# A change to a kernel

A Trainium2 kernel in Tile. Each change is traced through the code before it is run; then its result is given, and at the end why.

## The inputs

From the reference program:

~~~python
D_MODEL = 1024
BATCH = 1
SEQ = 2048
DEPTH = 2
EPS = 1e-6
D_LRU = 384
LRU_HEADS = 6
LRU_HEAD_DIM = D_LRU // LRU_HEADS
CONV_WIDTH = 4
LRU_C = 8.0
MLA_HEADS = 6
QK_NOPE_DIM = 64
QK_ROPE_DIM = 32
V_HEAD_DIM = 64
D_MLA = MLA_HEADS * V_HEAD_DIM
Q_LORA_RANK = 384
KV_LORA_RANK = 256
ROPE_BASE = 10000.0
Q_BLOCK = 128
POOL_WINDOWS = (2, 4, 8, 16)
POOL_GROUP_DIM = 64
D_POOL = POOL_GROUP_DIM * len(POOL_WINDOWS)
D_MIX = D_LRU + D_MLA + D_POOL
IN_SIZES = (D_LRU, D_LRU, Q_LORA_RANK, KV_LORA_RANK, QK_ROPE_DIM, D_MLA, D_POOL, D_POOL)
D_IN = sum(IN_SIZES)
kernel_name = "hybrid_lru_mla_pool_trunk"
_drawn_inputs = setup_inputs
def setup_inputs(seed: int = 0) -> dict:
    key = jax.random.key(seed)
    ks = jax.random.split(key, 20)
    def nrm(k, shape, scale):
        return scale * jax.random.normal(k, shape, jnp.float32)
    u = jax.random.uniform(ks[9], (DEPTH, D_LRU), jnp.float32, minval=0.9, maxval=0.999)
    s = u ** (1.0 / LRU_C)
    lru_lambda = jnp.log(s) - jnp.log1p(-s)
    return {
        "x": nrm(ks[0], (BATCH, SEQ, D_MODEL), 1.0),
        "norm_g": 1.0 + nrm(ks[1], (DEPTH, D_MODEL), 0.02),
        "w_in": nrm(ks[2], (DEPTH, D_MODEL, D_IN), D_MODEL ** -0.5),
        "conv_w": nrm(ks[3], (DEPTH, CONV_WIDTH, D_LRU), CONV_WIDTH ** -0.5),
        "conv_b": nrm(ks[4], (DEPTH, D_LRU), 0.01),
        "w_rg": nrm(ks[5], (DEPTH, LRU_HEADS, LRU_HEAD_DIM, LRU_HEAD_DIM), LRU_HEAD_DIM ** -0.5),
        "b_rg": nrm(ks[6], (DEPTH, D_LRU), 0.01),
        "w_ig": nrm(ks[7], (DEPTH, LRU_HEADS, LRU_HEAD_DIM, LRU_HEAD_DIM), LRU_HEAD_DIM ** -0.5),
        "b_ig": nrm(ks[8], (DEPTH, D_LRU), 0.01),
        "lru_lambda": lru_lambda,
        "q_norm_g": 1.0 + nrm(ks[10], (DEPTH, Q_LORA_RANK), 0.02),
        "w_uq": nrm(ks[11], (DEPTH, Q_LORA_RANK, MLA_HEADS * (QK_NOPE_DIM + QK_ROPE_DIM)), Q_LORA_RANK ** -0.5),
        "kv_norm_g": 1.0 + nrm(ks[12], (DEPTH, KV_LORA_RANK), 0.02),
        "w_ukv": nrm(ks[13], (DEPTH, KV_LORA_RANK, MLA_HEADS * (QK_NOPE_DIM + V_HEAD_DIM)), KV_LORA_RANK ** -0.5),
        "w_pool": nrm(ks[14], (DEPTH, len(POOL_WINDOWS), POOL_GROUP_DIM, POOL_GROUP_DIM), POOL_GROUP_DIM ** -0.5),
        "pool_scale": 1.0 + nrm(ks[15], (DEPTH, D_POOL), 0.1),
        "w_out": nrm(ks[16], (DEPTH, D_MIX, D_MODEL), D_MIX ** -0.5),
        "final_norm_g": 1.0 + nrm(ks[17], (D_MODEL,), 0.02),
    }
def setup_inputs(seed=0):
    import zlib
    import numpy as np
    out = dict(_drawn_inputs(seed))
    spreads = {}
    factors = {'norm_g': 3.911,
     'b_rg': 8.0,
     'b_ig': 8.0,
     'q_norm_g': 8.0,
     'kv_norm_g': 8.0,
     'final_norm_g': 2.876}
    for name, (base, spread) in spreads.items():
        noise = np.random.default_rng([zlib.crc32(name.encode()), seed]).standard_normal(out[name].shape)
        drawn = base * np.exp(spread * noise) if base else spread * noise
        out[name] = __import__('jax').numpy.asarray(drawn.astype(out[name].dtype))
    for name, factor in factors.items():
        out[name] = (out[name] * factor).astype(out[name].dtype)
    return out
~~~

## The kernel

This version passes the check below. Parts that the changes do not touch are left out, as marked.

~~~python
import numpy as np
import concourse.bacc as bacc
import concourse.bass as bass
import concourse.tile as tile
from concourse import mybir
from concourse.bass_utils import run_bass_kernel_spmd
F32 = mybir.dt.float32
F32R = mybir.dt.float32r
F16 = mybir.dt.float16
BF16 = mybir.dt.bfloat16
I32 = mybir.dt.int32
AF = mybir.ActivationFunctionType
ALU = mybir.AluOpType
AX = mybir.AxisListType
PSUM = bass.MemoryType.PSUM
DRAM = bass.MemoryType.DRAM
L = 2
D = 1024
S = 2048
C = 512
NC = S // C
KD = D // 128
EPS = 1e-6
LN64 = float(np.log(64.0))
QK_SCALE = float(96.0 ** -0.5)
NZW = 6
RATES = (6, 5, 5)
WARM = 34
PT = 4
YG = 4
NL = 17
HL = 1
QE = 2
MP = (2, 2, 2, 2)
UL = 3
FINE = 2
BANKS = {"mm": 3, "ax": 2, "sm": 1, "po": 1, "su": 1}
PAR = {}
NPAR = 0
# ... lines 40 to 42 left out
RUNITS = [((p, c), (p, c + 1)) for p in range(3) for c in range(0, NC, 2)]
MAGIC = float(0x5F3759DF)
VH = 129
VW = 6 * VH
QB = 129
def body(nc, tc, a, ctx):
    pool = lambda name, side, **kw: tc.tile_pool(name=name, bufs=1, side=side, reuse_waits="tile", **kw)
    cst = ctx.enter_context(pool("cst", "left"))
    big = ctx.enter_context(pool("big", "left"))
    zwp = ctx.enter_context(pool("zwp", "left"))
    tp = ctx.enter_context(pool("tp", "left"))
    psum = ctx.enter_context(tc.tile_pool(name="psum", bufs=1, space=PSUM))
    dram = ctx.enter_context(tc.tile_pool(name="dram", bufs=1, space=DRAM))
    zwt = [zwp.tile([128, 8 * VW], F16, name=f"zw{i}") for i in range(2)]
    def T(name, dt=F32):
        return tp.tile([128, 512], dt, tag="t", bufs=7, name=name)
    def PS(tag, name):
        return psum.tile([128, 512], F32, tag=tag, bufs=BANKS[tag], name=name)
    def dbg(key, shape):
        if key in a:
            return a[key]
        return dram.tile(shape, F32, name=key)
    idb = cst.tile([128, 128], BF16, name="idb")
    mkk = cst.tile([128, 128], BF16, name="mkk")
    mkq = cst.tile([128, 512], BF16, name="mkq")
    on22 = cst.tile([128, 128], F32R, name="on22")
    ones = on22[:].bitcast(F32)
    idt = cst.tile([128, 128], F32, name="idt")
    junk = cst.tile([128, 512], BF16, name="junk")
    tiny = cst.tile([128, 2], F32, name="tiny")
    nm = cst.tile([128, 32], F16, name="nm")
    gp = cst.tile([128, L, 3, 4], F32, name="gp")
    par = cst.tile([128, NPAR], F32, name="par")
    gs = cst.tile([128, L, KD], F32, name="gs")
    hsc = cst.tile([128, L, 2], F32, name="hsc")
    hinv = cst.tile([128, L], F32, name="hinv")
    gsq = cst.tile([128, L], F32, name="gsq")
    def view(name, *shape):
        o, n = PAR[name]
        v = par[:, o : o + n]
        if len(shape) == 2:
            return v.rearrange("p (a b) -> p a b", a=shape[0])
        if len(shape) == 3:
            return v.rearrange("p (a b c) -> p a b c", a=shape[0], b=shape[1])
        return v
# ... lines 88 to 96 left out
    def masks():
        idf = T("idf")
        nc.sync.dma_start(idf[:, 0:384], a["masks"])
        nc.vector.tensor_copy(idb[:], idf[:, 0:128])
        nc.vector.tensor_copy(mkq[:, 384:512], idf[:, 128:256])
        nc.vector.tensor_copy(mkk[:], idf[:, 256:384])
# ... lines 103 to 128 left out
    def step(item):
        try:
            item[0] = clock[0] + max(1, next(item[1]))
        except StopIteration:
            side.remove(item)
    def spawn(gen):
        item = [clock[0], gen]
        side.append(item)
        step(item)
    def tick():
        clock[0] += 1
        for item in list(side):
            if item[0] <= clock[0]:
                step(item)
    fine = []
    def between():
        if fine and next(fine[0], None) is None:
            fine.pop(0)
    def pow2(ss, out):
        hb = tp.tile([128, 2], I32, tag="p2h", bufs=4, name="hb")
        o = out.bitcast(I32)
        if ss.shape[1] > 1:
            nc.vector.tensor_reduce(out[:, 0:1], ss, AX.X, ALU.add)
            ss = out[:, 0:1]
        nc.vector.tensor_scalar(o[:, 0:1], ss.bitcast(I32), 24, None, ALU.logical_shift_right)
        nc.vector.tensor_scalar(hb[:, 0:1], o[:, 0:1], -1.0, 203.0, ALU.mult, ALU.add)
        nc.vector.tensor_scalar(hb[:, 1:2], o[:, 0:1], 51.0, None, ALU.add)
        nc.vector.tensor_scalar(o, hb[:], 23, None, ALU.logical_shift_left)
    def gains():
        ps = PS("sm", "pp")
        for l in range(L):
            nc.scalar.activation(junk[:, 0:KD], ng[:, l, :], AF.Square, accum_out=gsq[:, l : l + 1])
        nc.tensor.matmul(ps[:, 0:L], ones, gsq[:], start=True, stop=True)
        for l in range(L):
            pow2(ps[:, l : l + 1], hsc[:, l, :])
            nc.vector.tensor_scalar(gs[:, l, :], ng[:, l, :], hsc[:, l, 0:1], 2.0 ** -4, ALU.mult, ALU.mult)
            nc.vector.tensor_scalar(hinv[:, l : l + 1], hsc[:, l, 1:2], 2.0 ** 4, None, ALU.mult)
    def small(name, n=2, dt=F32, bufs=4):
        return cst.tile([128, n], dt, tag=name, bufs=bufs, name=name)
    def prep(srcs, gains, outs, sc, tag="sm", done=None):
        raws = []
        ssq = tp.tile([128, 8], F32, tag="ssq", bufs=4, name="ssq")
        for src in srcs:
            kp, n = src.shape[1], src.shape[2]
            raw = T("raw")
            r = raw[:, 0 : kp * n].rearrange("p (k n) -> p k n", k=kp)
            nc.sync.dma_start(r, src)
            raws.append((raw, r, kp, n))
        yield 1
        for i, (raw, r, kp, n) in enumerate(raws):
            if gains is not None:
                nc.gpsimd.tensor_tensor(r, r, gains[i].unsqueeze(2).broadcast_to([128, kp, n]), ALU.mult)
            nc.scalar.activation(
                junk[:, 0 : kp * n], raw[:, 0 : kp * n], AF.Square, accum_out=ssq[:, i : i + 1]
            )
        yield 1
        ps = PS(tag, "pp")
        n = len(raws)
        nc.tensor.matmul(ps[:, 0:n], ones, ssq[:, 0:n], start=True, stop=True)
        pow2(ps[:, 0:n], sc)
        for (raw, r, kp, n), (hi, lo) in zip(raws, outs):
            nc.scalar.activation(hi, r, AF.Copy, scale=sc[:, 0:1])
            nc.vector.scalar_tensor_tensor(lo, r, sc[:, 0:1], hi, ALU.mult, ALU.subtract)
        if done is not None:
            done()
    def halve(acc, hi, lo):
        nc.scalar.activation(hi, acc, AF.Copy)
        nc.vector.tensor_tensor(lo, acc, hi.bitcast(F32), ALU.subtract)
        return hi, lo
    def colsum(ps, parts):
        for n, x in enumerate(parts):
            nc.tensor.matmul(ps, on22[:], x, start=n == 0, stop=n == 1)
    def rsqrt_compact(psrc, n, post):
        tr = T("tr")
        w = psrc.shape[1]
        nc.vector.transpose(tr[:, 0:w], psrc)
        v = tp.tile([128, w // 32], F32, tag="rv", bufs=3, name="rv")
        y = tp.tile([128, w // 32], F32, tag="ry", bufs=8, name="ry")
        t = tp.tile([128, w // 32], F32, tag="rt", bufs=3, name="rt")
        nc.vector.tensor_scalar(
            v[:], tr[:, 0:w].rearrange("p (b j) -> p b j", j=32)[:, :, 0], 1.0 / n, EPS, ALU.mult, ALU.add
        )
        nc.vector.tensor_scalar(t[:].bitcast(I32), v[:].bitcast(I32), 1, None, ALU.logical_shift_right)
        nc.vector.tensor_scalar(
            y[:].bitcast(I32), t[:].bitcast(I32), -1.0, MAGIC, ALU.mult, ALU.add
        )
        for i in range(3):
            nc.vector.tensor_tensor(t[:], y[:], y[:], ALU.mult)
            nc.vector.scalar_tensor_tensor(t[:], t[:], -0.5, v[:], ALU.mult, ALU.mult)
            nc.vector.scalar_tensor_tensor(y[:], t[:], 1.5, y[:], ALU.add, ALU.mult)
        if post != 1.0:
            nc.vector.tensor_scalar(y[:], y[:], post, None, ALU.mult)
        return y
    def rows(name, n, bufs):
        return tp.tile([128, n], F32, tag=name, bufs=bufs, name=name)
# ... lines 224 to 236 left out
    def spread(y, rb):
        nc.vector.transpose(
            rb.rearrange("p (b j) -> p b j", j=32), y[:].unsqueeze(2).broadcast_to([128, y.shape[1], 32])
        )
    ydr = [dbg(f"y{l}", [KD, 128, S]) for l in range(L)]
    sgd = [dbg(f"sg{l}", [3, 128, S]) for l in range(L)]
    krd = [dram.tile([NC, 32, 2, C], F16, name=f"kr{l}") for l in range(L)]
    wodr = [dram.tile([2, KD, 128, 2, 512], F16, name=f"wo{l}") for l in range(L)]
    xdr = [dbg(f"x{l}", [S, D]) for l in range(L)]
    PASSES = ((0, 0), (0, 1), (1, 0))
    CS = [slice(c * C, (c + 1) * C) for c in range(NC)]
    swap = [(i + 16) % 32 for i in range(32)]
    def piece(c, i):
        r = c * C + 128 * (i // 2)
        return slice(r, r + 128), slice(512 * (i % 2), 512 * (i % 2) + 512)
    def layer_start(l, rinv):
        zt = pool("zt", "right")
        st = {"l": l, "zw": {}, "zt": zt, "zp": zt.__enter__(), "x": a["x"] if l == 0 else xdr[l - 1]}
        hab = [big.tile([128, 2, KD, S // 2], F16, tag=t, name="h" + t) for t in "AB"]
        st["h"] = lambda i, k, c: hab[c // 2][:, i, k, C * (c % 2) : C * (c % 2) + C]
        def LT(name, dt=F32):
            return st["zp"].tile([128, 528], dt, tag="l", bufs=NL, name=name)
        st["LT"] = LT
        def hstage(c, pace, room=None):
            xs = []
            for i in range(8):
                xk = LT("xk")[:, 0:C] if room is None else room[i]
                r, f = piece(c, i)
                nc.sync.dma_start(xk, st["x"][r, f])
                xs.append(xk)
            if pace and room is None:
                yield 1
            if l == 0:
                ss = rows("ss", 8, 2)
                for i, x in enumerate(xs):
                    nc.scalar.activation(junk[:], x, AF.Square, accum_out=ss[:, i : i + 1])
                    if pace and i == 3 and c and room is None:
                        yield 1
                y = rsqrt_rows(ss[:])
            else:
                y = rinv[c]
            for i, x in enumerate(xs):
                w = y[:, i // 2 : i // 2 + 1]
                if i % 2:
                    nc.scalar.activation(x, x, AF.Copy, scale=w)
                else:
                    nc.vector.tensor_scalar(x, x, w, None, ALU.mult)
            for k in range(KD):
                ps = PS(("po", "su")[k % 2], "ht")
                for t in range(4):
                    nc.tensor.transpose(
                        ps[:, 128 * t : 128 * t + 128], xs[2 * t + k // 4][:, 128 * (k % 4) : 128 * (k % 4) + 128], idt[:]
                    )
                hi, lo, g = st["h"](0, k, c), st["h"](1, k, c), gs[:, l, k : k + 1]
                nc.scalar.activation(hi, ps[:], AF.Copy, scale=g)
                nc.vector.scalar_tensor_tensor(lo, ps[:], g, hi, ALU.mult, ALU.subtract)
                if pace and k % 2:
                    yield 1
        st["hstage"] = hstage
        return st
    ZSETS = ((0, 3, 15, 16, 17), (1, 4, 11, 13), (2, 5, 12, 14), (6, 7), (8, 9, 10))
    ZORDER = tuple(m for z in ZSETS for m in z)
    def zweight(st, m, tag="sm"):
        l = st["l"]
        x = ZORDER.index(m) % NZW
        w = zwt[x // 3][:, 2048 * (x % 3) : 2048 * (x % 3) + 2048].rearrange("p (i k n) -> p i k n", i=2, k=KD)
        sc = small("zsc", 4, bufs=16)
        st["zw"][m] = (w, sc)
        def done():
            nc.vector.tensor_tensor(sc[:, 2:3], sc[:, 1:2], hinv[:, l : l + 1], ALU.mult)
            nc.vector.tensor_scalar(sc[:, 3:4], sc[:, 2:3], 0.5, None, ALU.mult)
        ks = (slice(0, 4), slice(4, 8))
        return prep(
            [a["win"][l, m, :, k, :] for k in ks],
            None,
            [(w[:, 0, k, :], w[:, 1, k, :]) for k in ks],
            sc[:, 0:2],
            done=done,
            tag=tag,
        )
    zbank = [0]
    def zgroup(st, m, c, few):
        w, sc = st["zw"][m]
        zbank[0] += 1
        ps = PS("mm" if few else ("mm", "mm", "po", "mm", "su")[zbank[0] % 5], "zps")
        n = 0
        for k in range(KD):
            for i, j in PASSES:
                nc.tensor.matmul(
                    ps[:], w[:, i, k, :], st["h"](j, k, c), start=n == 0, stop=n == 3 * KD - 1
                )
                n += 1
            if k % FINE == FINE - 1:
                between()
        return ps, sc
    def layer(st):
        l = st["l"]
        last = l + 1 == L
        LT = st["LT"]
        mlq = pool("mlq", "left")
        mq = mlq.__enter__()
        mlk = pool("mlk", "left")
        mp = mlk.__enter__()
        lsa = mq.tile([128, 11, 528], F32, tag="cqh", name="lsa")
        lsb = mp.tile([128, 7, 528], F32, tag="ckh", name="lsb")
        ssy = cst.tile([128, NC, KD], F32, tag="ssy", bufs=2, name="ssy")
        def emit_y(y, k, c):
            nc.sync.dma_start(ydr[l][k, :, CS[c]], y)
            nc.scalar.activation(junk[:], y, AF.Square, accum_out=ssy[:, c, k : k + 1])
        groups = []
        for z in ZSETS:
            groups += [(m, c) for c in range(NC) for m in z]
            if z == (6, 7):
                groups.append(("kr", 0))
        uses = {m: [g for g, (n, _) in enumerate(groups) if n == m] for m in ZORDER}
        begin = {}
        for p in range(len(ZORDER)):
            m = ZORDER[p]
            if m in st["zw"]:
                continue
            free = uses[ZORDER[p - NZW]][-1] + 1 if p >= NZW else 0
            begin.setdefault(max(free, uses[m][0] - 6), []).append(m)
        gws = []
        def lru_weights():
            for j in range(3):
                gr = T("gr")
                g3 = gr[:, 0:256].rearrange("p (g m) -> p g m", g=2)
                nc.sync.dma_start(g3, a["wg"][l, j])
                gw = mq.tile([128, 2, 2, 128], F32R, tag="wq", bufs=3, name="gw")
                nc.scalar.activation(gw[:, 0], g3, AF.Copy)
                nc.vector.tensor_tensor(gw[:, 1], g3, gw[:, 0].bitcast(F32), ALU.subtract)
                gws.append(gw)
        def parted(x):
            xs = LT("xa", F32R)[:, 0:C], LT("xb", F32R)[:, 0:C]
            for t, h, o in ((xs[0], slice(0, 64), slice(64, 128)), (xs[1], slice(64, 128), slice(0, 64))):
                nc.scalar.activation(t[h], x[h], AF.Copy)
                nc.vector.tensor_tensor(t[o], x[h], t[h].bitcast(F32), ALU.subtract)
            return xs
        halo = cst.tile([128, 3, 4], F32, tag="halo", bufs=1, name="halo")
        nc.vector.memset(halo[:], 0.0)
        def scratch(c, n):
            x = 6 * (c % 2) + n
            return lsa[:, x, 0:C] if x < 11 else lsb[:, x - 11, 0:C]
# ... lines 380 to 407 left out
        def lru_out(j, c, ps, sc):
            sg = scratch(c, 5)
            nc.scalar.activation(sg, ps[:], AF.Tanh, scale=sc[:, 3:4])
            nc.vector.scalar_tensor_tensor(sg, sg, 1.0, ps[:], ALU.add, ALU.mult)
            yield YG + 1
            tr, ti, tt, hsn = (scratch(c, n) for n in (1, 2, 3, 4))
            nc.vector.scalar_tensor_tensor(ti, tr, 0.5, ti, ALU.mult, ALU.mult)
            nc.vector.tensor_tensor_scan(hsn, tt, ti, halo[:, j, 3:4], ALU.mult, ALU.add)
            nc.vector.tensor_copy(halo[:, j, 3:4], hsn[:, C - 1 : C])
            nc.vector.scalar_tensor_tensor(sg, sg, sc[:, 3:4], hsn, ALU.mult, ALU.mult)
            emit_y(sg, j, c)
        pws = {}
        H = 15
        def pool_weights(j):
            gr = T("gr")
            nc.sync.dma_start(gr[:, 0:128], a["wp"][l, j])
            pw = LT("pw", F32R)[:, 0:256].rearrange("p (i m) -> p i m", i=2)
            nc.scalar.activation(pw[:, 0], gr[:, 0:128], AF.Copy)
            nc.vector.tensor_tensor(pw[:, 1], gr[:, 0:128], pw[:, 0].bitcast(F32), ALU.subtract)
            prev = tp.tile([128, 16], F32, tag="phalo", bufs=2, name="prev")
            nc.vector.memset(prev[:], 0.0)
            pws[j] = (pw, prev)
        pg_ = {}
        def pool_in(j, c, ps, sc):
# ... lines 432 to 456 left out
            pg = PS("ax", "pg")
            for n, (i, q) in enumerate(PASSES):
                nc.tensor.matmul(pg[:], pw[:, i, :], (xh, xl)[q][:, 0:C], start=n == 0, stop=n == 2)
            sg, yf, done = pg_[j, c]
            nc.vector.scalar_tensor_tensor(sg, sg, yf[:, 0:1], pg[:], ALU.mult, ALU.mult)
            emit_y(sg, 6 + j, c)
        def pool_gate(j, c, ps, sc):
            sg = LT("sg")[:, 0:C]
            nc.scalar.activation(sg, ps[:], AF.Tanh, scale=sc[:, 3:4])
            nc.vector.scalar_tensor_tensor(sg, sg, 1.0, ps[:], ALU.add, ALU.mult)
            yf = small("yf", 1, bufs=4)
            nc.vector.tensor_tensor(yf[:], sc[:, 3:4], pscl[:, l, j : j + 1], ALU.mult)
            pg_[j, c] = (sg, yf, None)
            return
            yield
        hats = {}
        lat = {}
        def latent(kind, i, c, ps, sc):
            n = 2 if kind == "k" else 3
            if kind not in hats:
                nm = "ckh" if kind == "k" else "cqh"
                hats[kind] = (mp if kind == "k" else mq).tile([128, 2, n, S], F16, tag=nm, name=nm)
            hat = hats[kind]
            raw = LT("raw")[:, 0:C]
            nc.scalar.activation(raw, ps[:], AF.Copy, scale=sc[:, 2:3])
            if i == 0:
                lat[kind, c] = ([], LT("acc")[:, 0:C])
                nc.scalar.activation(lat[kind, c][1], raw, AF.Square)
            else:
                sq = LT("sq")[:, 0:C]
                nc.scalar.activation(sq, raw, AF.Square)
                nc.vector.tensor_tensor(lat[kind, c][1], lat[kind, c][1], sq, ALU.add)
            raws, acc = lat[kind, c]
            raws.append(raw)
            if i < n - 1:
                return
            parts = halve(acc, LT("sqh", F32R)[:, 0:C], LT("sql", F32R)[:, 0:C])
            yield 2
            pn = PS("sm", "pn")
            colsum(pn[:], parts)
            y = rsqrt_compact(pn[:], 128 * n, 512.0)
            rb = acc
            spread(y, rb)
            for i, r in enumerate(raws):
                nc.vector.tensor_tensor(r, r, rb, ALU.mult)
                nc.scalar.activation(hat[:, 0, i, CS[c]], r, AF.Copy)
                nc.vector.tensor_tensor(hat[:, 1, i, CS[c]], r, hat[:, 0, i, CS[c]], ALU.subtract)
                yield 1
            lat[kind, c] = "done"
        wr = mp.tile([128, 2, KD, 32], F16, tag="wr", name="wr")
        krt = mp.tile([128, 2, 512], F16, tag="krt", name="krt")
        def krope():
            ps = PS("ax", "krp")
            n = 0
            for k in range(KD):
                for i, j in PASSES:
                    for c in range(NC):
                        nc.tensor.matmul(
                            ps[32 * c : 32 * c + 32, :],
                            wr[:, i, k, :],
                            st["h"](j, k, c),
                            start=n == 0,
                            stop=n == 3 * KD - 1,
                            tile_position=(0, 32 * c),
                        )
                    n += 1
            kr, ksw = LT("kr")[:, 0:C], LT("ksw")[:, 0:C]
            ct, sn = LT("ct")[:, 0:C], LT("sn")[:, 0:C]
            nc.sync.dma_start(ct, a["cosk"])
            nc.sync.dma_start(sn, a["sink"])
            nc.scalar.activation(kr, ps[:], AF.Copy, scale=sig[:, 3:4])
            nc.vector.stream_shuffle(ksw, kr, mask=swap)
            nc.gpsimd.tensor_tensor(kr, kr, ct, ALU.mult)
            nc.gpsimd.tensor_tensor(ksw, ksw, sn, ALU.mult)
            nc.vector.tensor_tensor(kr, kr, ksw, ALU.add)
            nc.scalar.activation(krt[:, 0, :], kr, AF.Copy)
            nc.vector.tensor_tensor(krt[:, 1, :], kr, krt[:, 0, :], ALU.subtract)
            nc.sync.dma_start(krd[l].rearrange("c r i x -> (c r) i x"), krt[:])
        wk = mp.tile([128, 2, 2, 384], F16, name="wk")
        wv = mp.tile([128, 2, 2, 384], F16, name="wv")
        wq = []
        ksc, vsc, qsc, rsc = (small(n, 2, bufs=2) for n in ("ksc", "vsc", "qsc", "rsc"))
        sig = small("sig", 6, bufs=2)
        gbf = small("gbf", 3, bufs=2)
        def key_weights():
            yield from prep(
                [a["wukv"][l, :, i : i + 1, 0:384] for i in range(2)],
                [kg[:, l, i : i + 1] for i in range(2)],
                [(wk[:, 0, i : i + 1, :], wk[:, 1, i : i + 1, :]) for i in range(2)],
                ksc[:],
            )
            yield 1
            yield from prep([a["wkr"][l]], None, [(wr[:, 0], wr[:, 1])], rsc[:])
            nc.vector.tensor_scalar(rsc[:, 0:1], rsc[:, 0:1], hsc[:, l, 0:1], 2.0 ** -14, ALU.mult, ALU.mult)
            nc.vector.tensor_scalar(rsc[:, 1:2], rsc[:, 1:2], hsc[:, l, 1:2], 2.0 ** 14, ALU.mult, ALU.mult)
            nc.vector.tensor_scalar(sig[:, 0:1], ksc[:, 0:1], 0.25, None, ALU.mult)
            nc.vector.scalar_tensor_tensor(sig[:, 0:1], rsc[:, 0:1], 0.125, sig[:, 0:1], ALU.mult, ALU.min)
            nc.vector.tensor_scalar(sig[:, 1:2], ksc[:, 1:2], 4.0, None, ALU.mult)
            nc.vector.scalar_tensor_tensor(sig[:, 1:2], rsc[:, 1:2], 8.0, sig[:, 1:2], ALU.mult, ALU.max)
            nc.vector.scalar_tensor_tensor(sig[:, 2:3], ksc[:, 1:2], 2.0 ** -9, sig[:, 0:1], ALU.mult, ALU.mult)
            nc.vector.scalar_tensor_tensor(sig[:, 3:4], rsc[:, 1:2], 2.0 ** -10, sig[:, 0:1], ALU.mult, ALU.mult)
        def value_weights():
            yield from prep(
                [a["wukv"][l, :, i : i + 1, 384:768] for i in range(2)],
                [kg[:, l, i : i + 1] for i in range(2)],
                [(wv[:, 0, i : i + 1, :], wv[:, 1, i : i + 1, :]) for i in range(2)],
                vsc[:],
            )
            nc.vector.tensor_scalar(gbf[:], gbf[:], 4.0, vsc[:, 1:2], ALU.mult, ALU.mult)
        def query_weights():
            ks = (slice(0, 2), slice(2, 3))
            for _ in range(3):
                wq.append(mq.tile([128, 2, 3, 192], F16, tag="wq", bufs=3, name="wq"))
            yield from prep(
                [a["wuq"][l, p, :, k, :] for p in range(3) for k in ks],
                [qg[:, l, k] for p in range(3) for k in ks],
                [(wq[p][:, 0, k, :], wq[p][:, 1, k, :]) for p in range(3) for k in ks],
                qsc[:],
            )
            nc.vector.scalar_tensor_tensor(
                sig[:, 4:5], qsc[:, 1:2], 16.0 * QK_SCALE, sig[:, 1:2], ALU.mult, ALU.mult
            )
        def attn_gate(j, c, ps, sc):
            sg = LT("sg")[:, 0:C]
            nc.scalar.activation(sg, ps[:], AF.Tanh, scale=sc[:, 3:4])
            nc.vector.scalar_tensor_tensor(sg, sg, 1.0, ps[:], ALU.add, ALU.mult)
            nc.sync.dma_start(sgd[l][j, :, CS[c]], sg)
            if c == 0:
                nc.vector.tensor_copy(gbf[:, j : j + 1], sc[:, 3:4])
            return
            yield
        kq = []
        def head_tiles(p, where, tag):
            t = where.tile([128, 2, 4, S], F16, tag=tag, name=f"kq{p}")
            kq.append(t)
            nc.gpsimd.memset(t[96:97, :, 0, :], 32768.0)
            for h in range(2):
                for i in range(2):
                    nc.sync.dma_start(
                        t[64:96, h, i, :].rearrange("r (c x) -> r c x", c=NC), krd[l][:, :, i, :].rearrange("c r x -> r c x")
                    )
        def split64(p, i, c, ps, scale):
            t = tp.tile([128, 2, 512], F16, tag="t", bufs=7, name="pq")
            nc.scalar.activation(t[:, 0, :], ps[:], AF.Copy, scale=scale)
            nc.vector.scalar_tensor_tensor(t[:, 1, :], ps[:], scale, t[:, 0, :], ALU.mult, ALU.subtract)
            for h in range(2):
                nc.sync.dma_start(kq[p][0:64, h, i : i + 2, CS[c]], t[64 * h : 64 * h + 64, :, :])
        def keys(p, c, tag):
            ps = PS(tag, "kps")
            for n in range(6):
                k, (i, j) = n // 3, PASSES[n % 3]
                nc.tensor.matmul(
                    ps[:], wk[:, i, k, 128 * p : 128 * p + 128], hats["k"][:, j, k, CS[c]], start=n == 0, stop=n == 5
                )
            split64(p, 0, c, ps, sig[:, 2:3])
        vt = [t[:].rearrange("p (t h x) -> p t h x", t=8, h=6) for t in zwt]
        def values_of(t, tag):
            ps = PS(tag, "vps")
            for n in range(6):
                k, (i, j) = n // 3, PASSES[n % 3]
                nc.tensor.matmul(
                    ps[:, 0:384], hats["k"][:, j, k, 128 * t : 128 * t + 128], wv[:, i, k, :],
                    start=n == 0, stop=n == 5,
                )
            v = vt[t // 8][:, t % 8]
            p3 = ps[:, 0:384].rearrange("p (h x) -> p h x", h=6)
            if t % 8 == 0:
                nc.gpsimd.memset(vt[t // 8][:, :, :, 128:129], 1.0)
            nc.scalar.activation(v[:, :, 64:128], p3, AF.Copy, scale=2.0 ** -11)
            nc.vector.scalar_tensor_tensor(
                v[:, :, 0:64], p3, 2.0 ** -11, v[:, :, 64:128], ALU.mult, ALU.subtract
            )
        def query(p, c, tag):
            ps = PS(tag, "qps")
            for n in range(9):
                k, (i, j) = n // 3, PASSES[n % 3]
                nc.tensor.matmul(
                    ps[:], wq[p][:, i, k, 0:128], hats["q"][:, j, k, CS[c]], start=n == 0, stop=n == 8
                )
            split64(p, 2, c, ps, 2.0 ** -13)
        def q_rope(x, tag):
            units = RUNITS[x]
            ps = PS(tag, "qrp")
            ct, sn, qs = T("ct"), T("sn"), T("qsw")
            nc.sync.dma_start(ct[:], a["rq"][x, 0])
            nc.sync.dma_start(sn[:], a["rq"][x, 1])
            for n in range(9):
                k, (i, j) = n // 3, PASSES[n % 3]
                for u, (p, c) in enumerate(units):
                    nc.tensor.matmul(
                        ps[64 * u : 64 * u + 64, :],
                        wq[p][:, i, k, 128:192],
                        hats["q"][:, j, k, CS[c]],
                        start=n == 0,
                        stop=n == 8,
                        tile_position=(0, 64 * u),
                    )
            nc.vector.stream_shuffle(qs[:], ps[:], mask=swap)
            nc.vector.scalar_tensor_tensor(ct[:], ps[:], 2.0 ** -13, ct[:], ALU.mult, ALU.mult)
            nc.vector.scalar_tensor_tensor(sn[:], qs[:], 2.0 ** -13, sn[:], ALU.mult, ALU.mult)
            nc.vector.tensor_tensor(ct[:], ct[:], sn[:], ALU.add)
            t = tp.tile([128, 2, 512], F16, tag="t", bufs=7, name="pr")
            nc.scalar.activation(t[:, 0, :], ct[:], AF.Copy)
            nc.vector.tensor_tensor(t[:, 1, :], ct[:], t[:, 0, :], ALU.subtract)
            for g, (p, c, h) in enumerate([(p, c, h) for p, c in units for h in range(2)]):
                nc.sync.dma_start(kq[p][64:96, h, 2:4, CS[c]], t[32 * g : 32 * g + 32, :, :])
        def row_max(qc, p, per):
            t = kq[p]
            mx = tp.tile([128, 8, 4], F32, tag="mx", bufs=1, name="mx")
            segs = [(h, j, s) for h in range(2) for j in range(4) for s in range(qc + 1)]
            for x, (h, j, s) in enumerate(segs):
                q0 = qc * C + 128 * j
                n = C if s < qc else 128 * (j + 1)
                pm = PS("ax", "pm")
                nc.tensor.matmul(
                    pm[:, 0:n], t[0:96, h, 2, q0 : q0 + 128], t[0:96, h, 0, s * C : s * C + n], start=True, stop=True
                )
                m = mx[:, 4 * h + j, s : s + 1]
                if s < qc:
                    nc.vector.tensor_reduce(m, pm[:], AX.X, ALU.max)
                else:
                    nc.vector.tensor_tensor_reduce(
                        out=pm[:, 0:n], in0=pm[:, 0:n], in1=mkq[:, C - n : C], op0=ALU.add, op1=ALU.max,
                        scale=1.0, scalar=-3.0e38, accum_out=m,
                    )
                if x % per == per - 1 and x < len(segs) - 1:
                    yield 1
            if qc:
                m8 = tp.tile([128, 8], F32, tag="m8", bufs=1, name="m8")
                nc.vector.tensor_reduce(m8[:], mx[:, :, 0 : qc + 1], AX.X, ALU.max)
                src = m8[:]
            else:
                src = mx[:, :, 0]
            nc.vector.tensor_scalar(nm[:, 0:8], src, -(2.0 ** -15), None, ALU.mult)
            nt = tp.tile([128, 32], F16, tag="nt", bufs=2, name="nt")
            nc.vector.transpose(nt[:], nm[:])
            nd = dram.tile([128, 32], F16, name=f"nm{l}_{qc}_{p}")
            nc.sync.dma_start(nd[:], nt[:])
            rows = nd[:].rearrange("(g r) x -> r g x", g=4)
            for h in range(2):
                nc.sync.dma_start(
                    t[96:97, h, 2, CS[qc]].rearrange("o (j g x) -> o j g x", j=4, g=4),
                    rows[4 * h : 4 * h + 4].unsqueeze(0),
                )
        units = [(qc, p) for qc in range(NC) for p in range(3)]
        maxed = set()
        def maxima(us, per):
            for u in us:
                while (u[1], u[0] // 2) not in have:
                    yield 1
                if u not in maxed:
                    yield from row_max(*u, per[u[0]])
                    maxed.add(u)
        def early():
            for t in range(6):
                values_of(t, "ax")
                yield 1
            head_tiles(0, big, "A")
            for c in range(NC):
                keys(0, c, "ax")
                yield 1
            for c in range(2):
                while lat.get(("q", c)) != "done":
                    yield 1
                query(0, c, "ax")
                yield 1
            q_rope(0, "ax")
            yield 1
            for qc in range(2):
                yield from row_max(qc, 0, 3)
                maxed.add((qc, 0))
        wosc = small("wosc", 2, bufs=2)
        def out_prep():
            pieces = [(f, k) for k in range(KD) for f in range(2)]
            ssq = rows("sso", 16, 1)
            def load(f, k):
                raw = T("raw")
                nc.sync.dma_start(raw[:], a["wout"][l, k][:, 512 * f : 512 * f + 512])
                return raw
            for x in range(0, 16, 2):
                raws = [load(*fk) for fk in pieces[x : x + 2]]
                yield 1
                for i, raw in enumerate(raws):
                    nc.scalar.activation(junk[:], raw[:], AF.Square, accum_out=ssq[:, x + i : x + i + 1])
                yield 1
            ps = PS("sm", "pp")
            nc.tensor.matmul(ps[:, 0:16], ones, ssq[:], start=True, stop=True)
            pow2(ps[:, 0:16], wosc[:])
            for x in range(0, 16, 2):
                raws = [load(*fk) for fk in pieces[x : x + 2]]
                yield 1
                for (f, k), raw in zip(pieces[x : x + 2], raws):
                    w = tp.tile([128, 2, 512], F16, tag="t", bufs=7, name="wp")
                    nc.scalar.activation(w[:, 0], raw[:], AF.Copy, scale=wosc[:, 0:1])
                    nc.vector.scalar_tensor_tensor(
                        w[:, 1], raw[:], wosc[:, 0:1], w[:, 0], ALU.mult, ALU.subtract
                    )
                    nc.sync.dma_start(wodr[l][f, k], w[:])
                yield 2
        lru_weights()
        g1, g2, g3 = (NC * sum(len(z) for z in ZSETS[:n]) for n in (1, 2, 3))
        events = {
            g1 - 3: [lambda: pool_weights(0)],
            g2 - 3: [lambda: pool_weights(1)],
            18: [lambda: spawn(out_prep())],
            g2 + 4: [lambda: spawn(key_weights())],
            g3 + 2: [lambda: spawn(value_weights())],
            g3 + 9: [lambda: spawn(query_weights())],
            g3 + 10: [lambda: fine.append(early())],
        }
        for g, (m, c) in enumerate(groups):
            if g < g1 and (g == 0 or (g + HL) % len(ZSETS[0]) == 0):
                nxt = (g + HL) // len(ZSETS[0]) + (1 if l == 0 else 2)
                if nxt < NC:
                    early_room = [lsb[:, 3 + n, 0:C] for n in range(4)] + [lsa[:, (7 + n) % 11, 0:C] for n in range(10)]
                    spawn(st["hstage"](nxt, True, early_room if l == 0 and nxt == 1 else None))
            for ev in events.get(g, ()):
                ev()
            for w in begin.get(g, ()):
                spawn(zweight(st, w))
            if m == "kr":
                krope()
                tick()
                continue
            ps, sc = zgroup(st, m, c, g < g1)
            if m < 3:
                spawn(lru_in(m, c, ps, sc))
            elif m < 6:
                spawn(lru_out(m - 3, c, ps, sc))
            elif m < 8:
                spawn(latent("k", m - 6, c, ps, sc))
            elif m < 11:
                spawn(latent("q", m - 8, c, ps, sc))
            elif m < 13:
                spawn(pool_in(m - 11, c, ps, sc))
            elif m < 15:
                spawn(pool_gate(m - 13, c, ps, sc))
            else:
                spawn(attn_gate(m - 15, c, ps, sc))
            tick()
        while side:
            tick()
        st["zt"].__exit__(None, None, None)
        kqr = pool("kqr", "right")
        kqp = kqr.__enter__()
        head_tiles(1, big, "B")
        turn = [0]
        def bank():
            turn[0] += 1
            return ("mm", "po", "mm", "su", "sm")[turn[0] % 5]
        head_tiles(2, kqp, "C")
        have = {(0, 0)}
        rest = []
        for p in (1, 2):
            for n in range(5):
                rest += [lambda p=p, n=n: keys(p, n, bank())] if n < NC else []
                rest += [lambda t=5 * p + n + 1: values_of(t, bank())]
            if p < QE:
                rest += [lambda p=p: query(p, 0, bank()), lambda p=p: query(p, 1, bank())]
                rest += [lambda p=p: q_rope(2 * p, bank()), lambda p=p: have.add((p, 0))]
        spawn(maxima(units, MP))
        for f in rest:
            f()
# ... lines 820 to 825 left out
        def out_weights():
            for f in range(2):
                for k in range(KD):
                    w = ap_[0].tile([128, 2, 512], F16, tag="wo", bufs=16, name="wo")
                    nc.sync.dma_start(w[:], wodr[l][f, k])
                    wo[f, k] = w
                    if k % 2:
                        yield 1
        ready = {}
        def finish(qc, p, acc):
# ... lines 836 to 839 left out
            r = tp.tile([128, 4, 2], F32, tag="rv", bufs=3, name="r")
# ... lines 841 to 860 left out
        def scores(qc, p, kb, acc):
# ... lines 862 to 867 left out
            pw_ = pp.tile([128, 2, 512], F32, tag="p32", bufs=3, name="p32")
            ph = pw_[:].bitcast(BF16).rearrange("p h (n e) -> p h n e", e=2)[:, :, :, 1]
            pl = pp.tile([128, 2, 512], F16, tag="pl", bufs=2, name="pl")
# ... lines 871 to 880 left out
            def values():
# ... lines 882 to 895 left out
                if end:
                    spawn(finish(qc, p, acc))
            return values
        rinv = [None] * NC
        hurry = []
        def outproj(c, rate, tags, yb, keep=None):
# ... lines 902 to 919 left out
            if keep is not None:
                yield from outproj_last(c, rate, yb, f, *keep())
                return
            ss = rows("os", 8, 2)
# ... lines 924 to 940 left out
        def out_product(ps, yb, n, m):
            k, (i, j) = m // 3, PASSES[m % 3]
            nc.tensor.matmul(
                ps[:], yb[:, j, k, 128 * (n // 2) : 128 * (n // 2) + 128], wo[n % 2, k][:, i, :],
                start=m == 0, stop=m == 3 * KD - 1,
            )
# ... lines 947 to 972 left out
        def final(c):
            for f in range(2):
                g = T("g")
                nc.sync.dma_start(g[:], a["fgb"][:, 512 * f : 512 * f + 512])
                for t in range(4):
                    xk = T("xk")
                    r, h = piece(c, 2 * t + f)
                    nc.sync.dma_start(xk[:], xdr[l][r, h])
                    yield 1 if c == NC - 2 else 3
                    nc.vector.scalar_tensor_tensor(xk[:], xk[:], rinv[c][:, t : t + 1], g[:], ALU.mult, ALU.mult)
                    nc.sync.dma_start(a["out"][r, h], xk[:])
        xsrc = st["x"]
        fp_ = []
        def keep():
            xf = fp_[0].tile([128, 8, 512], F32, tag="x", bufs=1, name="xf")
            return xf, fp_[0].tile([128, D], F32, tag="g", bufs=1, name="fgb")
        def out_stream():
            for c in range(NC - 1):
                while ready.get(c, 0) < 3:
                    yield 1
                yb = ap_[0].tile([128, 2, KD, C], F16, tag="yb", bufs=1, name="yb")
                yield from outproj(c, RATES[c], ("sm",), yb)
                if last:
                    yield 1
                    spawn(final(c))
        def later_queries():
            for p, x in ((2, 0), (0, 1), (1, 1), (2, 1))[QE - 2 :]:
                for c in range(2 * x, 2 * x + 2):
                    query(p, c, ("sm", "mm")[c % 2])
                    yield 1
                q_rope(2 * p + x, "sm")
                have.add((p, x))
                yield 1
        lq = later_queries()
        spawn(lq)
        queue = []
        for u, (qc, p) in enumerate(units):
# ... lines 1010 to 1014 left out
            if u == UL:
# ... lines 1016 to 1019 left out
                ap_.append(att.__enter__())
                spawn(out_weights())
                spawn(out_stream())
            for kb in range(nk):
                queue.append(scores(qc, p, kb, acc))
# ... lines 1025 to 1032 left out
        yb3 = big.tile([128, 2, KD, C], F16, tag="B", name="yb3")
# ... lines 1034 to 1036 left out
        if last:
            fin = pool("fin", "right")
            fp_.append(fin.__enter__())
        spawn(pre)
        for _ in range(PT):
            tick()
# ... lines 1043 to 1046 left out
        if not last:
# ... lines 1048 to 1050 left out
            def starts():
                yield 2
                yield from nst["hstage"](0, True)
                yield from nst["hstage"](1, True)
            def weights(ms):
                for m in ms:
                    yield from zweight(nst, m, "ax")
            spawn(starts())
            spawn(weights(ZORDER[:NZW]))
            while side:
                tick()
# ... lines 1062 to 1068 left out
    nc.sync.dma_start(idt[:], a["masks"][:, 0:128])
    gains()
    warm = PS("su", "warm")
    for _ in range(WARM):
        nc.tensor.matmul(warm[:], mkq[:, 0:128], mkq[:], start=True, stop=True)
    st = layer_start(0, None)
    first = [zweight(st, m) for m in ZORDER[:NZW]]
    spawn(st["hstage"](0, True))
    spawn(first[0])
    tick()
    tick()
    tick()
    for g in first[1:]:
        spawn(g)
        tick()
    gate_params(st["LT"]("sp"))
    masks()
    while side:
        tick()
    for l in range(L):
        st = layer(st)
def arrange(x, norm_g, w_in, conv_w, conv_b, w_rg, b_rg, w_ig, b_ig, lru_lambda,
            q_norm_g, w_uq, kv_norm_g, w_ukv, w_pool, pool_scale, w_out, final_norm_g):
    f = np.float32
    A = lambda v: np.ascontiguousarray(np.asarray(v))
# ... lines 1094 to 1098 left out
    ins["win"] = A(np.stack([wk_[:, :, :, s : s + 128] for s in starts], axis=1))
    ins["wkr"] = A(wk_[:, :, :, 1408:1440])
    par["ng"] = A(np.asarray(norm_g).reshape(L, KD, 128).transpose(2, 0, 1))
    prm = np.zeros((128, L, 3, 8), f)
# ... lines 1103 to 1143 left out
    two = lambda t, c: np.tile(t[:, C * c : C * c + C], (2, 1))
# ... lines 1145 to 1158 left out
def launch(nc, ins, outs):
    from contextlib import ExitStack
    a = {}
    for k, v in ins.items():
        a[k] = nc.dram_tensor(k, v.shape, F32, kind="ExternalInput").ap()
    for k, s in outs.items():
        a[k] = nc.dram_tensor(k, s, F32, kind="ExternalOutput").ap()
    with tile.TileContext(nc) as tc, ExitStack() as ctx:
        body(nc, tc, a, ctx)
    if not nc.is_finalized():
        nc.finalize()
def kernel(**arrays):
    ins = arrange(**arrays)
    nc = bacc.Bacc("TRN2", target_bir_lowering=False, num_devices=1)
    launch(nc, ins, {"out": [S, D]})
    r = run_bass_kernel_spmd(nc, [ins], core_ids=[0])
    return np.ascontiguousarray(r.results[0]["out"])[None]
~~~

## The check

Each version is built for the chip and then run in the instruction-level simulator with its race detector on. The run must end, and the outputs must be finite and agree with the reference within bounds. A version can fail by a data race, a semaphore race, a deadlock, NaN or inf, wrong values, a read of memory that it has not written, or a refusal by the build. The simulator fills memory that was never written with NaN and refuses most reads of bytes that still belong to an earlier tile. Tile gives a tile its slot at its first write; tiles of one tag take their slots in the order in which the code first writes them, while other ready work may be reordered; a deadlock over slots is found when the kernel is built.

## Change 1, to the kernel above

~~~diff
--- before.py
+++ after.py
@@ -165,7 +165,7 @@
             nc.vector.tensor_scalar(hinv[:, l : l + 1], hsc[:, l, 1:2], 2.0 ** 4, None, ALU.mult)
     def small(name, n=2, dt=F32, bufs=4):
         return cst.tile([128, n], dt, tag=name, bufs=bufs, name=name)
-    def prep(srcs, gains, outs, sc, tag="sm", done=None):
+    def prep(srcs, gains, outs, sc, tag="sm", done=None, late=1):
         raws = []
         ssq = tp.tile([128, 8], F32, tag="ssq", bufs=4, name="ssq")
         for src in srcs:
@@ -181,7 +181,7 @@
             nc.scalar.activation(
                 junk[:, 0 : kp * n], raw[:, 0 : kp * n], AF.Square, accum_out=ssq[:, i : i + 1]
             )
-        yield 1
+        yield late
         ps = PS(tag, "pp")
         n = len(raws)
         nc.tensor.matmul(ps[:, 0:n], ones, ssq[:, 0:n], start=True, stop=True)
@@ -296,7 +296,7 @@
         return st
     ZSETS = ((0, 3, 15, 16, 17), (1, 4, 11, 13), (2, 5, 12, 14), (6, 7), (8, 9, 10))
     ZORDER = tuple(m for z in ZSETS for m in z)
-    def zweight(st, m, tag="sm"):
+    def zweight(st, m, tag="sm", late=1):
         l = st["l"]
         x = ZORDER.index(m) % NZW
         w = zwt[x // 3][:, 2048 * (x % 3) : 2048 * (x % 3) + 2048].rearrange("p (i k n) -> p i k n", i=2, k=KD)
@@ -313,6 +313,7 @@
             sc[:, 0:2],
             done=done,
             tag=tag,
+            late=late,
         )
     zbank = [0]
     def zgroup(st, m, c, few):
@@ -491,7 +492,7 @@
             if i < n - 1:
                 return
             parts = halve(acc, LT("sqh", F32R)[:, 0:C], LT("sql", F32R)[:, 0:C])
-            yield 2
+            yield 3
             pn = PS("sm", "pn")
             colsum(pn[:], parts)
             y = rsqrt_compact(pn[:], 128 * n, 512.0)
@@ -544,9 +545,10 @@
                 [kg[:, l, i : i + 1] for i in range(2)],
                 [(wk[:, 0, i : i + 1, :], wk[:, 1, i : i + 1, :]) for i in range(2)],
                 ksc[:],
+                late=2,
             )
             yield 1
-            yield from prep([a["wkr"][l]], None, [(wr[:, 0], wr[:, 1])], rsc[:])
+            yield from prep([a["wkr"][l]], None, [(wr[:, 0], wr[:, 1])], rsc[:], late=2)
             nc.vector.tensor_scalar(rsc[:, 0:1], rsc[:, 0:1], hsc[:, l, 0:1], 2.0 ** -14, ALU.mult, ALU.mult)
             nc.vector.tensor_scalar(rsc[:, 1:2], rsc[:, 1:2], hsc[:, l, 1:2], 2.0 ** 14, ALU.mult, ALU.mult)
             nc.vector.tensor_scalar(sig[:, 0:1], ksc[:, 0:1], 0.25, None, ALU.mult)
@@ -561,6 +563,7 @@
                 [kg[:, l, i : i + 1] for i in range(2)],
                 [(wv[:, 0, i : i + 1, :], wv[:, 1, i : i + 1, :]) for i in range(2)],
                 vsc[:],
+                late=2,
             )
             nc.vector.tensor_scalar(gbf[:], gbf[:], 4.0, vsc[:, 1:2], ALU.mult, ALU.mult)
         def query_weights():
@@ -572,6 +575,7 @@
                 [qg[:, l, k] for p in range(3) for k in ks],
                 [(wq[p][:, 0, k, :], wq[p][:, 1, k, :]) for p in range(3) for k in ks],
                 qsc[:],
+                late=2,
             )
             nc.vector.scalar_tensor_tensor(
                 sig[:, 4:5], qsc[:, 1:2], 16.0 * QK_SCALE, sig[:, 1:2], ALU.mult, ALU.mult
@@ -662,7 +666,7 @@
                 nc.sync.dma_start(kq[p][64:96, h, 2:4, CS[c]], t[32 * g : 32 * g + 32, :, :])
         def row_max(qc, p, per):
             t = kq[p]
-            mx = tp.tile([128, 8, 4], F32, tag="mx", bufs=1, name="mx")
+            mx = tp.tile([128, 8, 4], F32, tag="mx", bufs=2, name="mx")
             segs = [(h, j, s) for h in range(2) for j in range(4) for s in range(qc + 1)]
             for x, (h, j, s) in enumerate(segs):
                 q0 = qc * C + 128 * j
@@ -682,7 +686,7 @@
                 if x % per == per - 1 and x < len(segs) - 1:
                     yield 1
             if qc:
-                m8 = tp.tile([128, 8], F32, tag="m8", bufs=1, name="m8")
+                m8 = tp.tile([128, 8], F32, tag="m8", bufs=2, name="m8")
                 nc.vector.tensor_reduce(m8[:], mx[:, :, 0 : qc + 1], AX.X, ALU.max)
                 src = m8[:]
             else:
@@ -710,6 +714,7 @@
         def early():
             for t in range(6):
                 values_of(t, "ax")
+                yield 1
                 yield 1
             head_tiles(0, big, "A")
             for c in range(NC):
@@ -773,7 +778,7 @@
             for ev in events.get(g, ()):
                 ev()
             for w in begin.get(g, ()):
-                spawn(zweight(st, w))
+                spawn(zweight(st, w, late=2))
             if m == "kr":
                 krope()
                 tick()
~~~

### Trace

1. Hunks in order.
 - `prep` gains `late=1`; its second `yield 1` becomes `yield late`. Tags touched in time include `t` (7 slots), `ssq` (4) and PSUM `sm` (1 bank).
 - `zweight` takes `late` and passes it on.
 - `latent`: `yield 2` becomes `yield 3` before `pn` (`sm`), `tr` (`t`) and the writes of `hat`.
 - `key_weights` (two preps), `value_weights`, `query_weights`: `late=2`.
 - `mx` and `m8` go from one slot to two.
 - `early`: a second `yield 1` after each `values_of`.
 - The group loop spawns `zweight(st, w, late=2)`.

2. Group numbers. Set 0 is g=5c+pos (0..19), set 1 is 20+4c+pos (20..35), set 2 is 36+4c+pos (36..51), set 3 is 52+2c+pos (52..59), `kr` is 60, set 4 is 61+3c+pos (61..72). A generator spawned in group g at clock T meets T+1 in the tick after g, and T+3 in the tick after g+2. So `prep` now writes its weights after g+2 instead of g+1.

3. Are the z weights still written before `zgroup` reads them? `begin` uses `max(free, uses[m][0] - 6)`.
 - p=6 (m=4): free 16, first use 21, begin 16, written after 18.
 - p=7 (m=11): begin 17, written after 19, used at 22. p=8 (m=13): begin 18, written after 20, used at 23.
 - p=11 (m=12): old occupant m=1 last read at 32, begin 33, written after 35, used at 38. p=12 (m=14): begin 34, written after 36, used at 39.
 - p=9 and 10: 30 and 31, written after 32 and 33, used at 36 and 37. p=13 and 14: 46 and 47, used at 52 and 53.
 - p=15..17: 55, 56, 57, written after 57, 58, 59, used at 61, 62, 63.
 The margin is at least two groups everywhere. `done` fills `sc[:, 2:4]` in the same step. The old weights are read before each `begin`, so the later write harms nothing.

4. The other weights. `key_weights` starts at 40: stage three at T+3, the second prep at T+4, its stage three at T+7, after group 46; `krope` at 60 reads `wr` and `sig`. `value_weights` starts at 54 and is written after 56; the first `values_of` is in group 62. `query_weights` starts at 61 and is written after 63; `query(0, 0)` waits for `lat["q", 0]`, which step 6 puts later. All definitions precede their reads.

5. `hats["k"]` is read by `early` with no `lat` test. Is c=3 there in time? Its last `latent` is spawned at 59; T+3 is the tick after 61 (i=0), after 62 (i=1). `early` enters at 62, and four `between()` calls come per group (k=1,3,5,7). With two yields per `values_of`, six of them take 12 calls, groups 62 to 64; `keys(0, 0..3)` take calls 13 to 16, in group 65. `values_of(0..5)` need c=0 and c=1 only, which finished before 62. They write `zwt[0]`, whose last weights (m=7) are read at 59. The order holds.

6. Does `early` still end? `lat["q", 1]`: spawned at 66, pn at T+3, three yields, "done" at T+6, the tick after 71. So `query(0, 1)` runs in group 72, which has four calls: the query, `q_rope(0)`, then `row_max(0, 0)` segments 0-2 and 3-5. Ten calls are needed from there, so six remain when the loop ends. Before the change "done" came after 70, giving eight calls; two remained there too.

7. Consequence of that remainder. `fine` belongs to `body`, so a remainder left over would resume in layer 1's `zgroup` on layer 0's `kq[0]`. The base passes, so its remainder must be consumed somewhere among lines left out (820 to 825, 1010 to 1032, or `scores`). With one `mx` slot in the base, `maxima` starting (0,1) while `early` held `mx` would block, so in the base the consumption should precede the start of (0,1) by `maxima`. The exact line is not visible.

8. New effect: (0,0) is not in `maxed` when `spawn(maxima(units, MP))` runs, so `maxima` starts a second `row_max(0, 0)` at once. Its `mx` is the second live one: slot 1 is `early`'s, slot 2 `maxima`'s. With the old single slot this would be a cycle; `bufs=2` gives it room. If the remainder is drained before a tick, `early` finishes (0,0), releasing slot 1, then row_max(1,0) takes slot 1, and `maxima` resumes in slot 2. No cycle. If instead enough ticks came first for (1,0) to be in `have`, `maxima` would go on to (0,1) and want a third `mx` with `early` still holding one: a possible deadlock that printed lines cannot settle.

9. Values under the duplicate: scores for the maximum use `t[0:96]`, without row 96, so both runs compute the same maximum and write the same row 96. `nm`, `nt` and the DRAM tile `nm{l}_{qc}_{p}` are ordered by Tile. The operands of `query(0, 1)` and `q_rope(0)` are written before that spawn (step 6).

10. Slots of tag `t`. At 16: two raws; 17: `gr` and two raws; 18: two from `out_prep`, two from m=13. That is nine requests against seven slots, before m=4's stage three in program order. Is it a cycle? `gr` needs only its split into `pw`, `out_prep`'s raws only a Square, and m=4's stage three only `sm`; none needs a later `t`. The DMA waits and other ready work goes on.

11. Can `sm` and `t` lock each other through `pn` and `tr`? At 61 `query_weights` takes six raws; `latent` k, c=3 asks for `tr` after 61. `out_prep` ended after 57 and the z raws were freed after 59, so `tr` has the seventh slot, frees `pn`, and the `sm` bank passes on. At 54 to 57: value raws (2), m=8, m=9 and m=10 (6), `out_prep` (2 raws and 2 `wp`), `tr` after 55 and after 57. `out_prep`'s tiles free without `sm`, so `tr` gets one. `ssq`: at most four live, and each is released before a fifth is needed.

12. `LT`: the latents hold their tiles one tick longer but allocate none after the yield; their release needs `sm` and `t`, closed above. `head_tiles(0, big, "A")` now comes in group 65, before `hab` A's last read at 66; those reads do not depend on it, and four `pq` tiles leave three `t` slots for `tr`. The growth in space is 160 bytes per partition.

13. Weighing: no ordering of definition and use is broken by the delays. The riskiest new access is the second `row_max(0, 0)` beside the suspended one, closed by `bufs=2` on `mx` provided the hidden drain comes before the ticks. The forecast is a pass; the residual risk is a deadlock over `mx`.

Verdict before the run: it passes the check (chance of passing: 75 in 100).

### Result

The version passed the check. It also gave the right result on a Trainium2 chip.

## Why change 1 passed

A near version deadlocked:

~~~text
DeadlockException: Deadlock detected!
Tile mx_4534 (needed by I-4537, InstCustomDveAnt from kernel.py::682) is waiting for a slot of tag 'mx' (without tag= or offset=, a tile's tag is its name) of pool 'tp' (bufs=1); all of that tag's slots are held by mx_4447.
Tile pm_4553 (needed by I-4554, InstMatmult from kernel.py::675) is waiting for a slot of tag 'ax' of pool 'psum' (bufs=2); all of that tag's slots are held by pm_4535, pm_4538.
Tile qps_5062 (needed by I-5063, InstMatmult from kernel.py::637) is waiting for a slot of tag 'sm' of pool 'psum' (bufs=1); all of that tag's slots are held by qrp_4985.
[cut]
~~~

From that version to this one:

~~~diff
--- before.py
+++ after.py
@@ -667,5 +667,5 @@
         def row_max(qc, p, per):
             t = kq[p]
-            mx = tp.tile([128, 8, 4], F32, tag="mx", bufs=1, name="mx")
+            mx = tp.tile([128, 8, 4], F32, tag="mx", bufs=2, name="mx")
             segs = [(h, j, s) for h in range(2) for j in range(4) for s in range(qc + 1)]
             for x, (h, j, s) in enumerate(segs):
@@ -687,5 +687,5 @@
                     yield 1
             if qc:
-                m8 = tp.tile([128, 8], F32, tag="m8", bufs=1, name="m8")
+                m8 = tp.tile([128, 8], F32, tag="m8", bufs=2, name="m8")
                 nc.vector.tensor_reduce(m8[:], mx[:, :, 0 : qc + 1], AX.X, ALU.max)
                 src = m8[:]
~~~

The longer wait in `latent` (`yield 3`) holds `early()` back at `lat["q", 1]`, so that the group loop ends with its `row_max(0, 0)` suspended after segments 0-5 of 8, so `(0, 0)` is not in `maxed`. `spawn(maxima(units, MP))` then finds `(0, 0)` in `have` but not in `maxed`, and starts a second `row_max(0, 0)` at once. Two `mx` tiles are live together.

What keeps this right is `tag="mx", bufs=2`. Only `early()` and `maxima` run `row_max`, and each holds one `mx` at a time, so two slots suffice.

The near version has `bufs=1`. Its message says that `mx_4534` waits while `mx_4447` holds the only slot, and that `pm_4535` and `pm_4538` hold both `ax` banks. I-4537, the first write of `mx_4534`, is at line 682, the reduce for `s == qc`, so that tile begins a unit with `qc = 0`. The only such unit of `early()` is the one already suspended, so `mx_4534` is from `maxima` and `mx_4447` from `early()`. The older tile's remaining segments need `ax` banks; those banks wait for their reduces, I-4537 the first, which write the newer `mx`. The message does not say whose `pm_4553` is.

In the kernel before the change, `early()` had eight calls instead of four after `lat["q", 1]`, so `(0, 0)` was already in `maxed` and one slot was enough.

The rule, that a tile needs a free slot of its tag, comes from the message.

The trace in hindsight. Step 8 decided it: the second `row_max(0, 0)` and `bufs=2`. The counts in step 6 hold: ten calls needed, four available, six left.

Step 8 is false where it says that `maxima` would "want a third mx with early still holding one: a possible deadlock". By then its own `(0, 0)` tile is finished and its slot free, so no more than two are live in either order. Step 13's condition "provided the hidden drain comes before the ticks" falls with it.

Step 7 reasons about the drain from left-out lines. The pass settles that no build deadlock remains; the near run confirms that a single slot deadlocks. Where the remainder is drained stays unprinted.

To carry over. When a change delays a generator that shares work with another one, check whether its completion mark is still set before the second starts, and count the live tiles of each single-slot tag that both would hold.
